# A change to a kernel

A Trainium2 kernel in Tile. Each change is traced through the code before it is run; then its result is given, and at the end why.

## The inputs

From the reference program:

~~~python
D_MODEL = 1024
BATCH = 1
SEQ = 1024
DEPTH = 2
EXPAND = 2
D_INNER = EXPAND * D_MODEL
N_HEADS = 8
HEAD_QK = D_MODEL // N_HEADS
HEAD_V = D_INNER // N_HEADS
QK_W = N_HEADS * HEAD_QK
CONV_K = 4
CHUNK = 64
NORM_EPS = 1e-6
N_MIXERS = 2
N_GDN = (DEPTH + 1) // 2
N_MLSTM = DEPTH // 2
GDN_IN = 2 * QK_W + 2 * D_INNER + 2 * N_HEADS
MLSTM_IN = 2 * QK_W + 3 * D_INNER + 2 * N_HEADS
kernel_name = 'hybrid_gdn_mlstm_interleaved'
_drawn_inputs = setup_inputs
def setup_inputs(seed: int = 0) -> dict:
    key = jax.random.key(seed)
    ks = jax.random.split(key, 16)
    nrm = jax.random.normal
    x = nrm(ks[0], (BATCH, SEQ, D_MODEL), jnp.float32)
    norm_w = 1.0 + 0.02 * nrm(ks[1], (DEPTH, D_MODEL), jnp.float32)
    final_norm_w = 1.0 + 0.02 * nrm(ks[2], (D_MODEL,), jnp.float32)
    gdn_w_in = nrm(ks[3], (N_GDN, D_MODEL, GDN_IN), jnp.float32) * D_MODEL ** -0.5
    gdn_conv_w = nrm(ks[4], (N_GDN, CONV_K, 2 * QK_W + D_INNER), jnp.float32) * CONV_K ** -0.5
    gdn_a_log = jnp.log(jax.random.uniform(ks[5], (N_GDN, N_HEADS), jnp.float32, 1.0, 16.0))
    dt = jnp.exp(jax.random.uniform(ks[6], (N_GDN, N_HEADS), jnp.float32, jnp.log(1e-3), jnp.log(1e-1)))
    gdn_dt_bias = dt + jnp.log(-jnp.expm1(-dt))
    gdn_norm_w = 1.0 + 0.02 * nrm(ks[7], (N_GDN, HEAD_V), jnp.float32)
    gdn_w_out = nrm(ks[8], (N_GDN, D_INNER, D_MODEL), jnp.float32) * D_INNER ** -0.5
    mlstm_w_in = nrm(ks[9], (N_MLSTM, D_MODEL, MLSTM_IN), jnp.float32) * D_MODEL ** -0.5
    mlstm_conv_w = nrm(ks[10], (N_MLSTM, CONV_K, 2 * QK_W), jnp.float32) * CONV_K ** -0.5
    mlstm_i_bias = 0.1 * nrm(ks[11], (N_MLSTM, N_HEADS), jnp.float32)
    mlstm_f_bias = jnp.linspace(3.0, 6.0, N_HEADS, dtype=jnp.float32)[None, :] + 0.1 * nrm(ks[12], (N_MLSTM, N_HEADS), jnp.float32)
    mlstm_norm_w = 1.0 + 0.02 * nrm(ks[13], (N_MLSTM, HEAD_V), jnp.float32)
    mlstm_w_out = nrm(ks[14], (N_MLSTM, D_INNER, D_MODEL), jnp.float32) * D_INNER ** -0.5
    return {'x': x, 'norm_w': norm_w, 'final_norm_w': final_norm_w,
            'gdn_w_in': gdn_w_in, 'gdn_conv_w': gdn_conv_w, 'gdn_a_log': gdn_a_log, 'gdn_dt_bias': gdn_dt_bias,
            'gdn_norm_w': gdn_norm_w, 'gdn_w_out': gdn_w_out,
            'mlstm_w_in': mlstm_w_in, 'mlstm_conv_w': mlstm_conv_w, 'mlstm_i_bias': mlstm_i_bias,
            'mlstm_f_bias': mlstm_f_bias, 'mlstm_norm_w': mlstm_norm_w, 'mlstm_w_out': mlstm_w_out}
def setup_inputs(seed=0):
    import zlib
    import numpy as np
    out = dict(_drawn_inputs(seed))
    spreads = {}
    factors = {'final_norm_w': 7.719, 'gdn_norm_w': 5.015, 'mlstm_i_bias': 64.0, 'mlstm_norm_w': 33.368}
    for name, (base, spread) in spreads.items():
        noise = np.random.default_rng([zlib.crc32(name.encode()), seed]).standard_normal(out[name].shape)
        drawn = base * np.exp(spread * noise) if base else spread * noise
        out[name] = __import__('jax').numpy.asarray(drawn.astype(out[name].dtype))
    for name, factor in factors.items():
        out[name] = (out[name] * factor).astype(out[name].dtype)
    return out
~~~

## The kernel

This version passes the check below.

~~~python
from contextlib import ExitStack
from itertools import chain
import concourse.bass as bass
import concourse.tile as tile
from concourse import mybir
from concourse.masks import make_identity
from concourse._compat import with_exitstack
F32 = mybir.dt.float32
F32R = mybir.dt.float32r
BF16 = mybir.dt.bfloat16
AF = mybir.ActivationFunctionType
ALU = mybir.AluOpType
AX = mybir.AxisListType
PSUM = bass.MemoryType.PSUM
P = 128
T = 1024
D = 1024
NT = T // P
KT = D // P
H = 8
DK = 128
DV = 256
ET = DV // P
QK = H * DK
DI = H * DV
EPS = 1e-6
NEG = -1e30
BLK = 32
NB = P // BLK
DIAG = BLK * P + BLK
HT = 4
QB, KB, SOLVE, F1, F2, F3 = 4, 3, 1, 3500, 3000, 2500
TH = HT * P
@with_exitstack
def hybrid_kernel(ctx, tc, x_in, norm_w, final_norm_w, gdn_w_in, gdn_conv_w, gdn_a_log, gdn_dt_bias, gdn_norm_w,
                  gdn_w_out, mlstm_w_in, mlstm_conv_w, mlstm_i_bias, mlstm_f_bias, mlstm_norm_w, mlstm_w_out, out):
    nc = tc.nc
    mm = nc.tensor.matmul
    V, A, G = nc.vector, nc.scalar, nc.gpsimd
    const = ctx.enter_context(tc.tile_pool(name="const", bufs=1))
    big = ctx.enter_context(tc.tile_pool(name="big", bufs=1))
    wp = ctx.enter_context(tc.tile_pool(name="wp", bufs=2))
    hp = ctx.enter_context(tc.tile_pool(name="hp", bufs=2))
    sp = ctx.enter_context(tc.tile_pool(name="sp", bufs=2))
    dp = ctx.enter_context(tc.tile_pool(name="dp", bufs=1, space=bass.MemoryType.DRAM))
    pw = ctx.enter_context(tc.tile_pool(name="pw", bufs=8, space=PSUM))
    banks = {"p": 2, "b": 2, "c": 2, "d": 2}
    def pwork(name, tag="b"):
        return pw.tile([P, 512], F32, tag=tag, bufs=banks[tag], name=name)
    x = [big.tile([P, D], F32, name=f"x{c}") for c in range(NT)]
    def load_w(src, name):
        raw = wp.tile([P, KT, src.shape[1]], F32, tag="wraw", bufs=2, name=f"{name}_raw")
        nc.sync.dma_start(raw, src.rearrange("(k p) n -> p k n", p=P))
        return raw
    for c in range(NT):
        nc.sync.dma_start(x[c], x_in[0, c * P:(c + 1) * P, :])
        if c == 0:
            nw0 = hp.tile([P, D], F32, tag="v", bufs=2, name="nw0")
            nc.sync.dma_start(nw0, norm_w[0].partition_broadcast(P))
        if c == HT - 1:
            wk0 = load_w(gdn_w_in[0][:, QK:QK + DK], "gk0")
            wg0 = load_w(gdn_w_in[0][:, 2 * QK + 2 * DI:2 * QK + 2 * DI + 2 * H], "ggate")
    ident = const.tile([P, P], F32, name="ident")
    make_identity(nc, ident)
    ones = const.tile([P, P], F32, name="ones")
    G.memset(ones, 1.0)
    tri = sp.tile([P, P], F32, tag="ghi", name="tri")
    G.affine_select(tri, ones, pattern=[[1, P]], compare_op=ALU.is_ge, fill=0.0, base=0, channel_multiplier=-1)
    tail = sp.tile([P, P], F32, tag="glo", name="tail")
    G.affine_select(tail, ones, pattern=[[-1, P]], compare_op=ALU.is_gt, fill=0.0, base=0, channel_multiplier=1)
    cmask = const.tile([P, P], F32, name="cmask")
    G.memset(cmask, 0.0)
    G.affine_select(cmask, cmask, pattern=[[1, P]], compare_op=ALU.is_ge, fill=NEG, base=0, channel_multiplier=-1)
    def block_mask(name, blocks):
        m = const.tile([P, P], F32, name=name)
        G.memset(m, 0.0)
        for j0, j1, i0, i1 in blocks:
            G.memset(m[:, i0:i1], 1.0)
            for base, step in ((-j0, 1), (j1 - 1, -1)):
                G.affine_select(m[:, i0:i1], m[:, i0:i1], pattern=[[0, i1 - i0]], compare_op=ALU.is_ge, fill=0.0,
                                base=base, channel_multiplier=step)
        return m
    dmask = block_mask("dmask", [(b, b + BLK, b, b + BLK) for b in range(0, P, BLK)])
    mhalf = const.tile([P, 8], F32, name="mhalf")
    G.memset(mhalf, -0.5)
    phalf = const.tile([P, 8], F32, name="phalf")
    G.memset(phalf, 0.5)
    junk_o = const.tile([P, DV], BF16, name="junk_o")
    def columns(src_rows, n, name):
        rows = sp.tile([n, P], F32, tag="w", name=f"{name}_rows")
        nc.sync.dma_start(rows, src_rows)
        ps = pwork(f"{name}_ps", "d")
        nc.tensor.transpose(ps[:, :n], rows, ident[:n, :n])
        cols = const.tile([P, n], F32, name=name)
        V.tensor_copy(cols, ps[:, :n])
        return cols
    gcw = columns(gdn_conv_w[0].rearrange("t (c p) -> (t c) p", p=P), 4 * 32, "gcw")
    mcw = columns(mlstm_conv_w[0].rearrange("t (c p) -> (t c) p", p=P), 4 * 16, "mcw")
    gnw = columns(gdn_norm_w[0].rearrange("(e p) -> e p", p=P), ET, "gnw")
    mnw = columns(mlstm_norm_w[0].rearrange("(e p) -> e p", p=P), ET, "mnw")
    alog = const.tile([P, H], F32, name="alog")
    nc.sync.dma_start(alog, gdn_a_log[0].partition_broadcast(P))
    dtb = const.tile([P, H], F32, name="dtb")
    nc.sync.dma_start(dtb, gdn_dt_bias[0].partition_broadcast(P))
    ibias = const.tile([P, H], F32, name="ibias")
    nc.sync.dma_start(ibias, mlstm_i_bias[0].partition_broadcast(P))
    fbias = const.tile([P, H], F32, name="fbias")
    nc.sync.dma_start(fbias, mlstm_f_bias[0].partition_broadcast(P))
    h_hi = big.tile([P, KT, T], F32R, name="h_hi")
    h_lo = big.tile([P, KT, T], F32R, name="h_lo")
    def rstd_of(c, name):
        s2 = sp.tile([P, 2], F32, tag="s2", bufs=4, name=f"{name}_s2")
        ss = sp.tile([P, 1], F32, tag="ss", bufs=8, name=f"{name}_ss")
        for i in range(2):
            junk = sp.tile([P, 512], BF16, tag="xs", bufs=2, name=f"{name}_sq{i}")
            A.activation(junk, x[c][:, i * 512:(i + 1) * 512], AF.Square, accum_out=s2[:, i:i + 1])
        V.tensor_tensor(ss, s2[:, 0:1], s2[:, 1:2], ALU.add)
        V.tensor_scalar(ss, ss, 1.0 / D, EPS, ALU.mult, ALU.add)
        G.tensor_tensor(ss, ss, mhalf[:, :1], ALU.pow)
        return ss
    def load_row(src, name):
        t = wp.tile([P, D], F32, tag="wraw", bufs=2, name=name)
        nc.sync.dma_start(t, src.partition_broadcast(P))
        return t
    def prenorm(layer, nw):
        for c in range(NT):
            rstd = rstd_of(c, f"n{layer}_{c}")
            dst = slice(c * P, (c + 1) * P)
            for i in range(2):
                ps = pwork(f"hT{layer}_{c}_{i}", "bc"[i] if layer == 0 else "b").rearrange("p (k t) -> p k t", k=4)
                hn = hp.tile([P, 512], F32, tag="acc", bufs=3, name=f"hn{layer}_{c}_{i}")
                s = slice(i * 512, (i + 1) * 512)
                if i:
                    G.tensor_tensor(hn, x[c][:, s], nw[:, s], ALU.mult)
                    A.activation(hn, hn, AF.Copy, scale=rstd)
                else:
                    V.scalar_tensor_tensor(hn, x[c][:, s], rstd, nw[:, s], ALU.mult, ALU.mult)
                for k in range(4):
                    nc.tensor.transpose(ps[:, k, :], hn[:, k * P:(k + 1) * P], ident)
                ks = slice(i * 4, i * 4 + 4)
                A.copy(h_hi[:, ks, dst], ps)
                V.tensor_tensor(h_lo[:, ks, dst], ps, h_hi.bitcast(F32)[:, ks, dst], ALU.subtract)
    def split(raw, name):
        shape = list(raw.shape)
        hi = wp.tile(shape, F32R, tag="ws_hi", bufs=3, name=f"{name}_hi")
        lo = wp.tile(shape, F32R, tag="ws_lo", bufs=3, name=f"{name}_lo")
        A.copy(hi, raw)
        G.tensor_tensor(lo, raw, hi.bitcast(F32), ALU.subtract)
        return hi, lo
    def proj(w, c0, name, sink, raw=None):
        raw = load_w(w[:, c0:c0 + P], name) if raw is None else raw
        parts = [split(raw[:, kh * 4:kh * 4 + 4, :], f"{name}_{kh}") for kh in range(2)]
        for half in range(2):
            yield from proj_half(parts, name, half, sink)
    def proj_half(parts, name, half, sink):
        ps = pwork(f"{name}_ps{half}", "p")
        ts = slice(half * TH, (half + 1) * TH)
        for k in range(KT):
            hi, lo = parts[k // 4]
            for i, (w_, h_) in enumerate(((hi, h_hi), (hi, h_lo), (lo, h_hi))):
                mm(ps, w_[:, k % 4, :], h_[:, k, ts], start=k == 0 and i == 0, stop=k == KT - 1 and i == 2)
            if k == KT - 1:
                sink(half, ps)
            yield 640
    def proj_t(w, c0, n, name):
        res = []
        for _ in proj(w, c0, name, lambda half, ps: res.append(ps)):
            pass
        return res
    def conv_silu(cw, ntile, tl, dst, name):
        col = lambda tap: cw[:, tap * ntile + tl:tap * ntile + tl + 1]
        last = sp.tile([P, 3], F32, tag="last", bufs=3, name=f"{name}_last")
        def sink(half, ps):
            d_ = dst(half)
            A.activation(d_, ps, AF.Copy, scale=col(3))
            if half == 0:
                V.tensor_copy(last, ps[:, TH - 3:])
            for d in (1, 2, 3):
                V.scalar_tensor_tensor(d_[:, d:], ps[:, :TH - d], col(3 - d), d_[:, d:], ALU.mult, ALU.add)
                if half:
                    V.scalar_tensor_tensor(d_[:, :d], last[:, 3 - d:], col(3 - d), d_[:, :d], ALU.mult, ALU.add)
            A.activation(d_, d_, AF.Silu)
        return sink
    def conv_qk(w, cw, ntile, h, st, name, raws={}):
        for nm, c0, tl in (("k", QK + h * DK, H + h), ("q", h * DK, h)):
            st[nm] = []
            def dst(half):
                st[nm].append(hp.tile([P, TH], F32, tag=nm, bufs=QB, name=f"{name}{nm}T{h}_{half}"))
                return st[nm][half]
            yield from proj(w, c0, f"{name}{nm}{h}", conv_silu(cw, ntile, tl, dst, f"{name}{nm}{h}"), raws.get(nm))
    def load_wout(w, h, nw, name):
        res = []
        for e in range(ET):
            r0 = h * DV + e * P
            hi = wp.tile([P, D], F32R, tag=f"wo_hi{e}", bufs=1, name=f"{name}_hi{e}")
            lo = wp.tile([P, D], F32R, tag=f"wo_lo{e}", bufs=1, name=f"{name}_lo{e}")
            for s in range(0, D, 512):
                raw = wp.tile([P, 512], F32, tag="woraw", bufs=2, name=f"{name}_{e}_{s}")
                nc.sync.dma_start(raw, w[r0:r0 + P, s:s + 512])
                A.activation(hi[:, s:s + 512], raw, AF.Copy, scale=nw[:, e:e + 1])
                V.scalar_tensor_tensor(lo[:, s:s + 512], raw, nw[:, e:e + 1], hi.bitcast(F32)[:, s:s + 512], ALU.mult,
                                       ALU.subtract)
            res.append((hi, lo))
        return res
    def gate_and_out(g, gate, wo, c, tag, name):
        gp = pwork(f"{name}_gp", "d")
        for e in range(ET):
            nc.tensor.transpose(gp[:, e * P:(e + 1) * P], g[:, e * P:(e + 1) * P], ident)
        g3 = g.rearrange("p (e t) -> p e t", e=ET)
        V.tensor_tensor(g3, gp[:, :DV].rearrange("p (e t) -> p e t", e=ET),
                        gate[c // HT][:, :, c % HT * P:(c % HT + 1) * P], ALU.mult)
        ghi = sp.tile([P, ET, P], F32R, tag="ghi", name=f"{name}_ghi")
        glo = sp.tile([P, ET, P], F32R, tag="glo", name=f"{name}_glo")
        A.copy(ghi, g3)
        V.tensor_tensor(glo, g3, ghi.bitcast(F32), ALU.subtract)
        yield
        for s in range(0, D, 512):
            ps = pwork(f"{name}_out{s}", tag)
            n = 0
            for e in range(ET):
                hi, lo = wo[e]
                for a, b in ((ghi, hi), (ghi, lo), (glo, hi)):
                    mm(ps, a[:, e, :], b[:, s:s + 512], start=n == 0, stop=n == 3 * ET - 1)
                    n += 1
            V.tensor_tensor(x[c][:, s:s + 512], x[c][:, s:s + 512], ps, ALU.add)
            yield
    def rms_factor(o_ps, extra, name):
        r = sp.tile([P, 1], F32, tag="r", bufs=4, name=f"{name}_r")
        A.activation(junk_o, o_ps[:, :DV], AF.Square, accum_out=r)
        V.scalar_tensor_tensor(r, r, 1.0 / DV, extra, ALU.mult, ALU.add)
        G.tensor_tensor(r, r, mhalf[:, :1], ALU.pow)
        return r
    def log1p_exp_neg_abs(t, name):
        z, s, s2, p = (sp.tile([P, H * NT], F32, tag=t, bufs=n, name=f"{name}_{t}") for t, n in
                       (("t", 1), ("xs", 2), ("sqr", 1), ("td", 1)))
        V.scalar_tensor_tensor(z, t, -1.0, t, ALU.mult, ALU.max)
        A.activation(z, z, AF.Exp, scale=-1.0)
        V.tensor_scalar(s, z, 2.0, None, ALU.add)
        V.reciprocal(s, s)
        V.tensor_tensor(s, s, z, ALU.mult)
        V.tensor_tensor(s2, s, s, ALU.mult)
        V.tensor_scalar(p, s2, 1.0 / 17, None, ALU.mult)
        for n in (15, 13, 11, 9, 7, 5, 3):
            V.scalar_tensor_tensor(p, p, 1.0 / n, s2, ALU.add, ALU.mult)
        V.scalar_tensor_tensor(p, p, 1.0, s, ALU.add, ALU.mult)
        V.tensor_scalar(p, p, 2.0, None, ALU.mult)
        return p
    hc = lambda t: t.rearrange("p (h c) -> p h c", c=NT)
    prenorm(0, nw0)
    def gate_columns(raw, name):
        n = 2 * H
        wg = sp.tile([P, KT, 2 * n], F32R, tag="nd", bufs=1, name=f"{name}_w")
        A.copy(wg[:, :, :n], raw)
        V.tensor_tensor(wg[:, :, n:], raw, wg.bitcast(F32)[:, :, :n], ALU.subtract)
        gt_ps = pwork(f"{name}_t")
        for half in range(2):
            ps = pwork(f"{name}_ps{half}", "p")
            for k in range(KT):
                for i, h_ in enumerate((h_hi, h_lo)):
                    mm(ps[:2 * n, :], wg[:, k, :], h_[:, k, half * TH:(half + 1) * TH], start=k == 0 and i == 0,
                       stop=k == KT - 1 and i == 1)
            row = hp.tile([2 * n, TH], F32, tag="acc", bufs=3, name=f"{name}_row{half}")
            A.copy(row, ps[:2 * n, :])
            for c in range(HT):
                c_ = (half * HT + c) * 2 * n
                nc.tensor.transpose(gt_ps[:, c_:c_ + 2 * n], row[:, c * P:(c + 1) * P], ident[:2 * n, :2 * n])
        parts = gt_ps[:, :NT * 2 * n].rearrange("p (c n) -> p n c", c=NT)
        res = sp.tile([P, n, NT], F32, tag="td", bufs=1, name=f"{name}_c")
        V.tensor_copy(res, parts[:, :n, :])
        V.tensor_tensor(res, res, parts[:, n:, :], ALU.add)
        return res
    NG = H * NT
    gt = gate_columns(wg0, "ggate")
    gk = lambda name: const.tile([P, H * NT], F32, name=name)
    a_t, beta = gk("a_t"), gk("beta")
    V.tensor_tensor(hc(a_t), gt[:, :H, :], dtb.unsqueeze(2).to_broadcast([P, H, NT]), ALU.add)
    A.activation(hc(beta), gt[:, H:, :], AF.Exp, scale=-1.0)
    V.tensor_scalar(beta, beta, 1.0, None, ALU.add)
    V.reciprocal(beta, beta)
    lp = log1p_exp_neg_abs(a_t, "sp")
    V.scalar_tensor_tensor(a_t, a_t, 0.0, lp, ALU.max, ALU.add)
    A.activation(alog, alog, AF.Exp)
    V.scalar_tensor_tensor(hc(a_t), hc(a_t), -1.0, alog.unsqueeze(2).to_broadcast([P, H, NT]), ALU.mult, ALU.mult)
    gcs, nlam, ekd, dec = gk("gcs"), gk("nlam"), gk("ekd"), gk("dec")
    cum = pwork("cum")
    mm(cum[:, :NG], tri, a_t, start=True, stop=True)
    mm(cum[:, NG:2 * NG], tail, a_t, start=True, stop=True)
    mm(cum[:, 2 * NG:3 * NG], ones, a_t, start=True, stop=True)
    V.tensor_copy(gcs, cum[:, :NG])
    A.activation(nlam, cum[:, :NG], AF.Exp)
    V.tensor_scalar(nlam, nlam, -1.0, None, ALU.mult)
    A.activation(ekd, cum[:, NG:2 * NG], AF.Exp)
    A.activation(dec, cum[:, 2 * NG:3 * NG], AF.Exp)
    gr_ps = pwork("gr_ps")
    nc.tensor.transpose(gr_ps[:NG, :P], gcs, ident)
    gr_sb = sp.tile([NG, P], F32, tag="rr", bufs=1, name="gr_sb")
    V.tensor_copy(gr_sb, gr_ps[:NG, :P])
    g_dram = dp.tile([H, T], F32, name="g_dram")
    nc.sync.dma_start(g_dram.rearrange("h (c t) -> (h c) t", t=P), gr_sb)
    def to_tokens(t, v, e, name):
        vp = pwork(name)
        for c in range(HT):
            nc.tensor.transpose(vp[:, c * P:(c + 1) * P], t[:, c * P:(c + 1) * P], ident)
        A.copy(v[:, :, e * P:(e + 1) * P], vp.rearrange("p (c d) -> p c d", c=HT))
    def gdn_v(h, st):
        st["vt"], st["v"] = {}, []
        for e in range(ET):
            def dst(half):
                t = st["vt"][e, half] = hp.tile([P, TH], F32, tag="acc", bufs=3, name=f"gvT{h}_{e}_{half}")
                return t
            yield from proj(gdn_w_in[0], 2 * QK + h * DV + e * P, f"gv{h}_{e}",
                            conv_silu(gcw, 32, 2 * H + 2 * h + e, dst, f"gv{h}_{e}"))
    def gdn_v_tokens(h, st, half):
        v = hp.tile([P, HT, DV], F32, tag="v", bufs=2, name=f"gv{h}_h{half}")
        st["v"].append(v)
        for e in range(ET):
            to_tokens(st["vt"][e, half], v, e, f"gvp{h}_{e}_{half}")
        G.tensor_tensor(v, v, st["irk"][:, half * HT:half * HT + HT].unsqueeze(2).to_broadcast([P, HT, DV]), ALU.mult)
    def gdn_z(h, st, e):
        raw = load_w(gdn_w_in[0][:, 2 * QK + DI + h * DV + e * P:][:, :P], f"gzp{h}_{e}")
        parts = [split(raw[:, kh * 4:kh * 4 + 4, :], f"gzp{h}_{e}_{kh}") for kh in range(2)]
        def sink(half, ps):
            if e == 0:
                st["gate"].append(hp.tile([P, ET, TH], F32, tag="gate", bufs=2, name=f"gz{h}_{half}"))
            A.activation(st["gate"][half][:, e, :], ps, AF.Silu)
        return [proj_half(parts, f"gzp{h}_{e}", half, sink) for half in range(2)]
    def gdn_prepare(h, st):
        sk = sp.tile([P, NT], F32, tag="sk", name=f"sk{h}")
        sq = sp.tile([P, NT], F32, tag="sq", name=f"sq{h}")
        b = sp.tile([P, NT], F32, tag="b", name=f"b{h}")
        irk = sp.tile([P, NT], F32, tag="irk", name=f"irk{h}")
        eq = sp.tile([P, NT], F32, tag="eq", name=f"eq{h}")
        nb = sp.tile([P, NT], F32, tag="nb", name=f"nb{h}")
        nd = sp.tile([NB * NT, BLK, BLK], F32, tag="nd", bufs=1, name=f"nd{h}")
        st.update(b=b, eq=eq, irk=irk, kd=[], at=[], nt=[], tt=[], nd=nd, gate=[])
        for half in range(2):
            q, k = st["q"][half], st["k"][half]
            g0 = h * NT + half * HT
            hs, gs = slice(half * HT, half * HT + HT), slice(g0, g0 + HT)
            for nm, t, s in (("k", k, sk), ("q", q, sq)):
                tp = pwork(f"tp{nm}{h}_{half}")
                for c in range(HT):
                    nc.tensor.transpose(tp[:, c * P:(c + 1) * P], t[:, c * P:(c + 1) * P], ident)
                junk = sp.tile([P, TH], F32, tag="sqr", bufs=1, name=f"sqr{nm}{h}_{half}")
                A.activation(junk, tp, AF.Square)
                V.tensor_reduce(s[:, hs], junk.rearrange("p (c d) -> p c d", c=HT), AX.X, ALU.add)
                if nm == "k":
                    kd = hp.tile([P, HT, P], F32, tag="kd", bufs=KB, name=f"kd{h}_{half}")
                    V.tensor_tensor(kd, tp.rearrange("p (c d) -> p c d", c=HT),
                                    ekd[:, gs].unsqueeze(2).to_broadcast([P, HT, P]), ALU.mult)
                    st["kd"].append(kd)
            V.tensor_scalar(sk[:, hs], sk[:, hs], EPS, None, ALU.add)
            V.reciprocal(b[:, hs], sk[:, hs])
            V.tensor_tensor(b[:, hs], b[:, hs], beta[:, gs], ALU.mult)
            V.tensor_scalar(nb[:, hs], b[:, hs], -1.0, None, ALU.mult)
            G.tensor_tensor(irk[:, hs], sk[:, hs], phalf[:, :HT], ALU.pow)
            V.tensor_scalar(eq[:, hs], sq[:, hs], 1e-6, EPS * DK, ALU.add, ALU.mult)
            grow_b = hp.tile([P, TH], F32, tag="rowb", bufs=1, name=f"growb{h}_{half}")
            nc.sync.dma_start(grow_b, g_dram[h, half * TH:(half + 1) * TH].partition_broadcast(P))
            at = hp.tile([P, HT, P], F32, tag="at", bufs=3, name=f"at{h}_{half}")
            nt = hp.tile([P, HT, P], F32, tag="nt", bufs=2, name=f"nt{h}_{half}")
            for c in range(HT):
                V.scalar_tensor_tensor(at[:, c, :], grow_b[:, c * P:(c + 1) * P], gcs[:, g0 + c:g0 + c + 1],
                                       cmask, ALU.subtract, ALU.min)
            A.activation(at, at, AF.Exp)
            for c2 in range(0, HT, 2):
                gq = pwork(f"gq{h}_{half}_{c2}").rearrange("p (c n i) -> p c n i", c=2, n=2)
                for c in range(2):
                    s_ = slice((c2 + c) * P, (c2 + c + 1) * P)
                    mm(gq[:, c, 0, :], k[:, s_], k[:, s_], start=True, stop=True)
                    mm(gq[:, c, 1, :], k[:, s_], q[:, s_], start=True, stop=True)
                for c in range(2):
                    cc = c2 + c
                    V.scalar_tensor_tensor(nt[:, cc, :], gq[:, c, 0, :], nb[:, half * HT + cc:half * HT + cc + 1],
                                           at[:, cc, :], ALU.mult, ALU.mult)
                V.tensor_tensor(at[:, c2:c2 + 2, :], gq[:, :, 1, :], at[:, c2:c2 + 2, :], ALU.mult)
            st["at"].append(at)
            st["nt"].append(nt)
            nt_dram = dp.tile([HT, NB * DIAG], F32, tag="nt", bufs=2, name=f"nt_dram{h}_{half}")
            nc.sync.dma_start(nt_dram[:, :P * P].rearrange("c (p i) -> p c i", i=P), nt)
            diag = nt_dram.rearrange("c (b r) -> c b r", r=DIAG)[:, :, :BLK * P]
            diag = diag.rearrange("c b (j i) -> c b j i", i=P)[:, :, :, :BLK]
            for c in range(HT):
                p0 = (half * HT + c) * NB
                nc.sync.dma_start(nd[p0:p0 + NB], diag[c])
            A.activation(grow_b, grow_b, AF.Exp)
            G.tensor_tensor(q, q, grow_b, ALU.mult)
            yield 3500
    def gdn_solve(h, st):
        nd = st["nd"]
        for j in range(1, BLK - 1):
            n = BLK - 1 - j
            pr = sp.tile([NB * NT, BLK * BLK // 4], F32, tag="xs", bufs=2, name=f"pr{h}_{j}")
            pr = pr[:, :j * n].rearrange("p (c r) -> p c r", c=j)
            V.tensor_tensor(pr, nd[:, :j, j:j + 1].to_broadcast([NB * NT, j, n]),
                            nd[:, j:j + 1, j + 1:].to_broadcast([NB * NT, j, n]), ALU.mult)
            V.tensor_tensor(nd[:, :j, j + 1:], nd[:, :j, j + 1:], pr, ALU.add)
            yield
        G.memset(nd.rearrange("p c r -> p (c r)")[:, ::BLK + 1], 1.0)
        st["tb"] = dp.tile([2, HT, P, BLK], F32, tag="tb", bufs=2, name=f"tb_dram{h}")
        nc.sync.dma_start(st["tb"].rearrange("h c (b j) i -> (h c b) (j i)", j=BLK), nd.rearrange("p c r -> p (c r)"))
    def gdn_merge(h, st, half):
        if True:
            nt = st["nt"][half]
            td = sp.tile([P, HT, BLK], F32, tag="td", bufs=1, name=f"td{h}_{half}")
            nc.sync.dma_start(td, st["tb"][half].rearrange("c p i -> p c i"))
            tt = hp.tile([P, HT, P], F32, tag="tt", bufs=2, name=f"tt{h}_{half}")
            V.tensor_tensor(tt.rearrange("p c (b i) -> p c b i", i=BLK),
                            td.unsqueeze(2).to_broadcast([P, HT, NB, BLK]),
                            dmask.rearrange("p (b i) -> p b i", i=BLK).unsqueeze(1).to_broadcast([P, HT, NB, BLK]),
                            ALU.mult)
            t_ = sp.tile([P, HT, 64], F32, tag="t", bufs=1, name=f"t{h}_{half}")
            V.transpose(t_[:64], tt[:64, :, :64])
            V.transpose(t_[64:96, :, :BLK], td[64:96])
            def level(name, n, tag, products):
                ps = pwork(f"{name}{h}_{half}", tag)[:, :HT * n].rearrange("p (c i) -> p c i", c=HT)
                for c in range(HT):
                    for o, l, r in products:
                        mm(ps[o:o + n, c, :], l(c), r(c), start=True, stop=True)
                return ps
            def copies(dst, src):
                for i, (d, s) in enumerate(zip(dst, src)):
                    (V.tensor_copy if i else A.copy)(d, s)
            xp = level("xp", 32, "b", [(32, lambda c: nt[:32, c, 32:64], lambda c: t_[:32, c, :32]),
                                       (96, lambda c: nt[64:96, c, 96:], lambda c: t_[64:96, c, :32])])
            xs = sp.tile([P, HT, 32], F32, tag="xs", bufs=2, name=f"xs{h}_{half}")
            copies((xs[32:64], xs[96:]), (xp[32:64], xp[96:]))
            yield 250
            yp = level("yp", 32, "b", [(32, lambda c: tt[32:64, c, 32:64], lambda c: xs[32:64, c, :]),
                                       (0, lambda c: xs[32:64, c, :], lambda c: tt[32:64, c, 32:64]),
                                       (64, lambda c: xs[96:, c, :], lambda c: tt[96:, c, 96:])])
            copies((t_[32:64, :, :32], tt[:32, :, 32:64], tt[64:96, :, 96:]), (yp[32:64], yp[:32], yp[64:96]))
            yield 550
            xp = level("xl", 64, "b", [(64, lambda c: nt[:64, c, 64:], lambda c: t_[:64, c, :])])
            xs = sp.tile([P, HT, 64], F32, tag="xs", bufs=2, name=f"xls{h}_{half}")
            A.copy(xs[64:], xp[64:])
            yield 430
            yp = level("yl", 64, "b", [(0, lambda c: xs[64:, c, :], lambda c: tt[64:, c, 64:])])
            A.copy(tt[:64, :, 64:], yp[:64])
            st["tt"].append(tt)
            yield 430
    def gdn_scan(h, st, wo, pump, opened):
        S = out_ = None
        def more():
            if out_ is None:
                pump(1300)
            else:
                next(out_)
        for c in range(NT):
            half, cc = divmod(c, HT)
            q, k = st["q"][half], st["k"][half]
            s_ = slice(cc * P, (cc + 1) * P)
            col = lambda t: t[:, h * NT + c:h * NT + c + 1]
            v = st["v"][half][:, cc, :]
            if S is None:
                rr = v
            else:
                ks = pwork(f"ks{h}_{c}", "c")
                mm(ks[:, :DV], k[:, s_], S, start=True, stop=True)
                rr = sp.tile([P, DV], F32, tag="rr", bufs=1, name=f"rr{h}_{c}")
                V.scalar_tensor_tensor(rr, ks[:, :DV], col(nlam), v, ALU.mult, ALU.add)
                more()
            yp = pwork(f"y{h}_{c}", "c")
            mm(yp[:, :DV], st["tt"][half][:, cc, :], rr, start=True, stop=True)
            w = sp.tile([P, DV], F32, tag="w", name=f"w{h}_{c}")
            A.activation(w, yp[:, :DV], AF.Copy, scale=st["b"][:, c:c + 1])
            more()
            Sn = None
            if c < NT - 1:
                spn = pwork(f"sn{h}_{c}", "c")
                mm(spn[:, :DV], st["kd"][half][:, cc, :], w, start=True, stop=True)
                Sn = sp.tile([P, DV + 1], F32, tag="S", name=f"S{h}_{c}")[:, :DV]
                if S is None:
                    V.tensor_copy(Sn, spn[:, :DV])
                else:
                    V.scalar_tensor_tensor(Sn, S, col(dec), spn[:, :DV], ALU.mult, ALU.add)
            op = pwork(f"o{h}_{c}", "c")
            if S is not None:
                mm(op[:, :DV], q[:, s_], S, start=True, stop=False)
            mm(op[:, :DV], st["at"][half][:, cc, :], w, start=S is None, stop=True)
            S = Sn
            r = rms_factor(op, st["eq"][:, c:c + 1], f"g{h}_{c}")
            A.activation(v, op[:, :DV], AF.Copy, scale=r)
            if c == HT - 1:
                opened.add("mid")
            pump(F1)
            out_ = gate_and_out(v, st["gate"], wo, c, "p" if h == H - 1 else "d", f"go{h}_{c}")
            next(out_)
            pump(F2)
        opened.add("end")
        pump(F3)
        next(out_)
        next(out_)
    def gdn_head(h, st, raws={}):
        yield from conv_qk(gdn_w_in[0], gcw, 32, h, st, "g", raws)
        v, prep = gdn_v(h, st), gdn_prepare(h, st)
        step = [None]
        def solve(n):
            for _ in range(n):
                if step[0] is not None and next(step[0], 0) == 0:
                    step[0] = None
        def run(it, n):
            for _ in range(n):
                yield next(it)
                solve(SOLVE)
        yield from run(v, 4)
        yield next(prep)
        yield "mid"
        yield from run(v, 4)
        yield next(prep)
        step[0] = gdn_solve(h, st)
        yield from run(v, 24)
        gdn_v_tokens(h, st, 0)
        yield 450
        z0 = gdn_z(h, st, 0)
        yield from run(z0[0], 8)
        solve(99)
        yield "end"
        gdn_v_tokens(h, st, 1)
        yield 450
        yield from z0[1]
        z1 = gdn_z(h, st, 1)
        m0, m1 = gdn_merge(h, st, 0), gdn_merge(h, st, 1)
        zs = chain(z1[0], z1[1])
        for m in (m0, m1):
            for u in m:
                yield u
                for _ in range(2):
                    yield next(zs)
        yield from zs
    with tc.manual_schedule(engines={mybir.EngineType.PE}):
        st = {}
        for _ in gdn_head(0, st, {"k": wk0}):
            pass
        for h in range(H):
            nst, opened = {}, set()
            head = gdn_head(h + 1, nst) if h < H - 1 else iter(())
            held = [None, 0]
            def pump(ns):
                held[1] += ns
                while held[1] > 0:
                    if held[0] is not None and held[0] not in opened:
                        held[1] = 0
                        return
                    u = next(head, None)
                    if u is None:
                        return
                    held[0] = u if isinstance(u, str) else None
                    held[1] -= 0 if held[0] else u
            if h == 0:
                wo = load_wout(gdn_w_out[0], h, gnw, f"gwo{h}")
            gdn_scan(h, st, wo, pump, opened)
            if h < H - 1:
                wo = load_wout(gdn_w_out[0], h + 1, gnw, f"gwo{h + 1}")
            pump(1e9)
            st = nst
    prenorm(1, load_row(norm_w[1], "nw1"))
    MG = 2 * QK + 3 * DI
    w1 = mlstm_w_in[0]
    mt_ = gate_columns(load_w(w1[:, MG:MG + 2 * H], "mgate"), "mgate")
    ig, lf = gk("ig"), gk("lf")
    V.tensor_tensor(hc(ig), mt_[:, :H, :], ibias.unsqueeze(2).to_broadcast([P, H, NT]), ALU.add)
    V.tensor_tensor(hc(lf), mt_[:, H:, :], fbias.unsqueeze(2).to_broadcast([P, H, NT]), ALU.add)
    lp = log1p_exp_neg_abs(lf, "ls")
    V.scalar_tensor_tensor(lf, lf, 0.0, lp, ALU.min, ALU.subtract)
    rp = pwork("rp")
    nc.tensor.transpose(rp[:NG, :P], ig, ident)
    nc.tensor.transpose(rp[:NG, P:2 * P], lf, ident)
    igr, lfr, b_r, m_r, mx = (sp.tile([NG, P], F32, tag=t, bufs=n, name=f"row{i}") for i, (t, n) in
                              enumerate((("w", 2), ("w", 2), ("ghi", 2), ("glo", 2), ("rr", 1))))
    V.tensor_copy(igr, rp[:NG, :P])
    V.tensor_copy(lfr, rp[:NG, P:2 * P])
    V.tensor_tensor_scan(b_r, ones[:NG, :], lfr, 0.0, ALU.mult, ALU.add)
    V.tensor_tensor_scan(m_r, lfr, igr, NEG, ALU.add, ALU.max)
    ep = pwork("ep")
    nc.tensor.transpose(ep[:1, :NG], b_r[:, P - 1:P], ident[:NG, :NG])
    nc.tensor.transpose(ep[:1, NG:2 * NG], m_r[:, P - 1:P], ident[:NG, :NG])
    er = hp.tile([1, 2 * NG], F32, tag="acc", bufs=3, name="er")
    V.tensor_copy(er, ep[:1, :2 * NG])
    me = sp.tile([1, NG], F32, tag="me", bufs=1, name="me")
    G.memset(me, 0.0)
    for h in range(H):
        o = h * NT
        V.tensor_tensor_scan(me[:, o + 1:o + NT], er[:, o:o + NT - 1], er[:, NG + o:NG + o + NT - 1], 0.0, ALU.add,
                             ALU.max)
    mc = pwork("mc")
    nc.tensor.transpose(mc[:NG, :1], me, ident[:1, :1])
    mp = sp.tile([NG, 1], F32, tag="mp", bufs=1, name="mp")
    V.tensor_copy(mp, mc[:NG, :1])
    V.scalar_tensor_tensor(m_r, b_r, mp, m_r, ALU.add, ALU.max)
    V.tensor_tensor(igr, igr, b_r, ALU.subtract)
    V.tensor_tensor(b_r, b_r, m_r, ALU.subtract)
    A.activation(lfr, b_r, AF.Exp, bias=mp)
    A.activation(mx, igr, AF.Exp, bias=b_r[:, P - 1:P])
    A.activation(m_r, m_r, AF.Exp, scale=-1.0)
    m_dram = dp.tile([2, NG, P], F32, name="m_dram")
    nc.sync.dma_start(m_dram[0], b_r)
    nc.sync.dma_start(m_dram[1], lfr)
    mrow = m_dram.rearrange("n (h c) t -> n h (c t)", c=NT)
    alpha, wkey, em = gk("alpha"), gk("wkey"), gk("em")
    for src, dst, scale in ((igr, alpha, 1.0), (mx, wkey, DK ** -0.5), (m_r, em, 1.0)):
        tp = pwork(f"cols_{dst.name}")
        nc.tensor.transpose(tp[:, :NG], src, ident[:NG, :NG])
        V.tensor_scalar(dst, tp[:, :NG], scale, None, ALU.mult)
    def mlstm_project(h):
        st = {"v": []}
        for _ in conv_qk(w1, mcw, 16, h, st, "m"):
            pass
        for half in range(2):
            va = hp.tile([P, HT, DV + 1], F32, tag="v", bufs=2, name=f"mv{h}_h{half}")
            G.memset(va[:, :, DV:DV + 1], 1.0)
            st["v"].append(va)
        for e in range(ET):
            ps = proj_t(w1, 2 * QK + h * DV + e * P, P, f"mv{h}_{e}")
            for half in range(2):
                t = hp.tile([P, TH], F32, tag="acc", bufs=3, name=f"mvT{h}_{e}_{half}")
                A.copy(t, ps[half])
                to_tokens(t, st["v"][half], e, f"mvp{h}_{e}_{half}")
        return st
    def mlstm_gate(h, st):
        st["gate"] = gate = [hp.tile([P, ET, TH], F32, tag="gate", bufs=2, name=f"mg{h}_{half}") for half in range(2)]
        for e in range(ET):
            ps = proj_t(w1, 2 * QK + DI + h * DV + e * P, P, f"mog{h}_{e}")
            for half in range(2):
                A.activation(gate[half][:, e, :], ps[half], AF.Sigmoid)
            ps = proj_t(w1, 2 * QK + 2 * DI + h * DV + e * P, P, f"mz{h}_{e}")
            for half in range(2):
                sz = hp.tile([P, TH], F32, tag="acc", bufs=3, name=f"msz{h}_{e}_{half}")
                A.activation(sz, ps[half], AF.Silu)
                V.tensor_tensor(gate[half][:, e, :], gate[half][:, e, :], sz, ALU.mult)
    def mlstm_prepare(h, st):
        st.update(kd=[], at=[], int=[])
        for half in range(2):
            q, k = st["q"][half], st["k"][half]
            hs = slice(half * TH, (half + 1) * TH)
            g0 = h * NT + half * HT
            rho_b = hp.tile([P, TH], F32, tag="rowb", bufs=1, name=f"rhob{h}_{half}")
            nc.sync.dma_start(rho_b, mrow[0, h, hs].partition_broadcast(P))
            int_b = hp.tile([P, TH], F32, tag="tt", bufs=2, name=f"intb{h}_{half}")
            nc.sync.dma_start(int_b, mrow[1, h, hs].partition_broadcast(P))
            tp = pwork(f"mtp{h}_{half}")
            for c in range(HT):
                nc.tensor.transpose(tp[:, c * P:(c + 1) * P], k[:, c * P:(c + 1) * P], ident)
            kd = hp.tile([P, HT, P], F32, tag="kd", bufs=KB, name=f"mkd{h}_{half}")
            V.tensor_tensor(kd, tp.rearrange("p (c d) -> p c d", c=HT),
                            wkey[:, g0:g0 + HT].unsqueeze(2).to_broadcast([P, HT, P]), ALU.mult)
            at = hp.tile([P, HT, P], F32, tag="at", bufs=3, name=f"mat{h}_{half}")
            for c in range(HT):
                V.scalar_tensor_tensor(at[:, c, :], rho_b[:, c * P:(c + 1) * P], alpha[:, g0 + c:g0 + c + 1], cmask,
                                       ALU.add, ALU.min)
            A.activation(at, at, AF.Exp)
            gp_ = pwork(f"mg{h}_{half}").rearrange("p (c i) -> p c i", c=HT)
            for c in range(HT):
                s_ = slice(c * P, (c + 1) * P)
                mm(gp_[:, c, :], k[:, s_], q[:, s_], start=True, stop=True)
            V.scalar_tensor_tensor(at, gp_, DK ** -0.5, at, ALU.mult, ALU.mult)
            V.tensor_tensor(q, q, int_b, ALU.mult)
            st["kd"].append(kd)
            st["at"].append(at)
            st["int"].append(int_b)
    def mlstm_scan(h, st, wo):
        S = None
        for c in range(NT):
            half, cc = divmod(c, HT)
            q = st["q"][half]
            s_ = slice(cc * P, (cc + 1) * P)
            va = st["v"][half][:, cc, :]
            op = pwork(f"mo{h}_{c}", "c")
            if S is not None:
                mm(op[:, :DV + 1], q[:, s_], S, start=True, stop=False)
            mm(op[:, :DV + 1], st["at"][half][:, cc, :], va, start=S is None, stop=True)
            if c < NT - 1:
                spn = pwork(f"msn{h}_{c}", "c")
                mm(spn[:, :DV + 1], st["kd"][half][:, cc, :], va, start=True, stop=True)
                Sn = sp.tile([P, DV + 1], F32, tag="S", name=f"mS{h}_{c}")
                if S is None:
                    V.tensor_copy(Sn, spn[:, :DV + 1])
                else:
                    last = (cc + 1) * P
                    V.scalar_tensor_tensor(Sn, S, st["int"][half][:, last - 1:last], spn[:, :DV + 1], ALU.mult, ALU.add)
                S = Sn
            den = sp.tile([P, 1], F32, tag="den", bufs=4, name=f"den{h}_{c}")
            nq = sp.tile([P, 1], F32, tag="nq", bufs=4, name=f"nq{h}_{c}")
            V.tensor_copy(nq, op[:, DV:DV + 1])
            V.scalar_tensor_tensor(den, nq, -1.0, nq, ALU.mult, ALU.max)
            V.tensor_tensor(den, den, em[:, h * NT + c:h * NT + c + 1], ALU.max)
            V.scalar_tensor_tensor(den, den, EPS, den, ALU.mult, ALU.mult)
            r = rms_factor(op, den, f"m{h}_{c}")
            g = sp.tile([P, DV], F32, tag="xs", bufs=2, name=f"mo{h}_{c}_g")
            A.activation(g, op[:, :DV], AF.Copy, scale=r)
            for _ in gate_and_out(g, st["gate"], wo, c, "p" if h == H - 1 else "d", f"mo{h}_{c}"):
                pass
    st = mlstm_project(0)
    mlstm_prepare(0, st)
    for h in range(H):
        mlstm_gate(h, st)
        wo = load_wout(mlstm_w_out[0], h, mnw, f"mwo{h}")
        mlstm_scan(h, st, wo)
        if h < H - 1:
            st = mlstm_project(h + 1)
            mlstm_prepare(h + 1, st)
    fw = load_row(final_norm_w, "fw")
    for c in range(NT):
        rstd = rstd_of(c, f"f{c}")
        V.scalar_tensor_tensor(x[c], x[c], rstd, fw, ALU.mult, ALU.mult)
        nc.sync.dma_start(out[0, c * P:(c + 1) * P, :], x[c])
_INS = ['x', 'norm_w', 'final_norm_w', 'gdn_w_in', 'gdn_conv_w', 'gdn_a_log', 'gdn_dt_bias', 'gdn_norm_w', 'gdn_w_out',
        'mlstm_w_in', 'mlstm_conv_w', 'mlstm_i_bias', 'mlstm_f_bias', 'mlstm_norm_w', 'mlstm_w_out']
_OUTS = [((1, T, D), 'float32')]
def kernel(**inputs):
    import numpy as _np
    import concourse.bacc as _bacc
    from concourse.bass_utils import run_bass_kernel_spmd as _run
    nc = _bacc.Bacc("TRN2", target_bir_lowering=False, num_devices=1, dynamic_dma_scratch_size=1024)
    arrays, args = {}, []
    for name in _INS:
        a = _np.ascontiguousarray(inputs[name])
        arrays[f"in_{name}_dram"] = a
        args.append(nc.dram_tensor(f"in_{name}_dram", a.shape, mybir.dt.from_np(a.dtype), kind="ExternalInput").ap())
    for i, (shape, dtype) in enumerate(_OUTS):
        dt = mybir.dt.from_np(_np.dtype(dtype))
        args.append(nc.dram_tensor(f"out_{i}_dram", shape, dt, kind="ExternalOutput").ap())
    with tile.TileContext(nc, schedule_with_timeline_sim=True) as tc:
        hybrid_kernel(tc, *args)
    r = _run(nc, [arrays], core_ids=[0])
    return r.results[0]["out_0_dram"]
~~~

## The check

Each version is built for the chip and then run in the instruction-level simulator with its race detector on. The run must end, and the outputs must be finite and agree with the reference within bounds. A version can fail by a data race, a semaphore race, a deadlock, NaN or inf, wrong values, a read of memory that it has not written, or a refusal by the build. The simulator fills memory that was never written with NaN and refuses most reads of bytes that still belong to an earlier tile. Tile gives a tile its slot at its first write; tiles of one tag take their slots in the order in which the code first writes them, while other ready work may be reordered; a deadlock over slots is found when the kernel is built. The race detector takes semaphore waits and drains, with what follows from them, as order. Queue order serves between TensorE's matmuls and transposes, except in the row-tile case below; on another engine it does not order a compute instruction's write after an earlier compute instruction's read, whatever the distance. It also counts as data races, when nothing orders them, two engines on one PSUM bank and 32-partition quadrant, reads included; two matmuls from different row tiles of one tiling mode into one bank and quadrant; and two Pool instructions in which different Q7 cores both read or both write the same 16 partitions, the cores being counted from each operand's start partition. A wait on an engine's compute instruction covers its earlier compute instructions. Most reads of SBUF or PSUM bytes last written under another tensor's name are refused, padding included.

## Change 1, to the kernel above

~~~diff
--- before.py
+++ after.py
@@ -29,7 +29,8 @@
 NB = P // BLK
 DIAG = BLK * P + BLK
 HT = 4
-QB, KB, SOLVE, F1, F2, F3 = 4, 3, 1, 3500, 3000, 2500
+HP, ZM, AHEAD = 0, 2, 20000
+QB, KB, SOLVE, F1, F2, F3 = 4, 3, 1, 3200, 2800, 2500
 TH = HT * P
 @with_exitstack
 def hybrid_kernel(ctx, tc, x_in, norm_w, final_norm_w, gdn_w_in, gdn_conv_w, gdn_a_log, gdn_dt_bias, gdn_norm_w,
@@ -349,6 +350,7 @@
                     V.tensor_tensor(kd, tp.rearrange("p (c d) -> p c d", c=HT),
                                     ekd[:, gs].unsqueeze(2).to_broadcast([P, HT, P]), ALU.mult)
                     st["kd"].append(kd)
+                yield 450
             V.tensor_scalar(sk[:, hs], sk[:, hs], EPS, None, ALU.add)
             V.reciprocal(b[:, hs], sk[:, hs])
             V.tensor_tensor(b[:, hs], b[:, hs], beta[:, gs], ALU.mult)
@@ -374,6 +376,8 @@
                     V.scalar_tensor_tensor(nt[:, cc, :], gq[:, c, 0, :], nb[:, half * HT + cc:half * HT + cc + 1],
                                            at[:, cc, :], ALU.mult, ALU.mult)
                 V.tensor_tensor(at[:, c2:c2 + 2, :], gq[:, :, 1, :], at[:, c2:c2 + 2, :], ALU.mult)
+                if c2 == 0:
+                    yield 900
             st["at"].append(at)
             st["nt"].append(nt)
             nt_dram = dp.tile([HT, NB * DIAG], F32, tag="nt", bufs=2, name=f"nt_dram{h}_{half}")
@@ -385,7 +389,7 @@
                 nc.sync.dma_start(nd[p0:p0 + NB], diag[c])
             A.activation(grow_b, grow_b, AF.Exp)
             G.tensor_tensor(q, q, grow_b, ALU.mult)
-            yield 3500
+            yield 900
     def gdn_solve(h, st):
         nd = st["nd"]
         for j in range(1, BLK - 1):
@@ -439,13 +443,17 @@
             A.copy(tt[:64, :, 64:], yp[:64])
             st["tt"].append(tt)
             yield 430
-    def gdn_scan(h, st, wo, pump, opened):
-        S = out_ = None
-        def more():
-            if out_ is None:
+    def gdn_scan(h, st, wo, pump, opened, last):
+        S, outs = None, {}
+        def out(c):
+            if c in outs:
+                next(outs[c], None)
+            elif not last:
                 pump(1300)
-            else:
-                next(out_)
+        def start(c):
+            g = st["v"][c // HT][:, c % HT, :]
+            outs[c] = gate_and_out(g, st["gate"], wo, c, "p" if last else "d", f"go{h}_{c}")
+            next(outs[c])
         for c in range(NT):
             half, cc = divmod(c, HT)
             q, k = st["q"][half], st["k"][half]
@@ -458,58 +466,72 @@
                 ks = pwork(f"ks{h}_{c}", "c")
                 mm(ks[:, :DV], k[:, s_], S, start=True, stop=True)
                 rr = sp.tile([P, DV], F32, tag="rr", bufs=1, name=f"rr{h}_{c}")
-                V.scalar_tensor_tensor(rr, ks[:, :DV], col(nlam), v, ALU.mult, ALU.add)
-                more()
+                with tc.high_priority(offset=HP):
+                    V.scalar_tensor_tensor(rr, ks[:, :DV], col(nlam), v, ALU.mult, ALU.add)
+                out(c - 2 if last else c - 1)
             yp = pwork(f"y{h}_{c}", "c")
             mm(yp[:, :DV], st["tt"][half][:, cc, :], rr, start=True, stop=True)
             w = sp.tile([P, DV], F32, tag="w", name=f"w{h}_{c}")
-            A.activation(w, yp[:, :DV], AF.Copy, scale=st["b"][:, c:c + 1])
-            more()
+            with tc.high_priority(offset=HP):
+                A.activation(w, yp[:, :DV], AF.Copy, scale=st["b"][:, c:c + 1])
+            if not last:
+                out(c - 1)
+            elif c:
+                start(c - 1)
             Sn = None
             if c < NT - 1:
                 spn = pwork(f"sn{h}_{c}", "c")
                 mm(spn[:, :DV], st["kd"][half][:, cc, :], w, start=True, stop=True)
                 Sn = sp.tile([P, DV + 1], F32, tag="S", name=f"S{h}_{c}")[:, :DV]
-                if S is None:
-                    V.tensor_copy(Sn, spn[:, :DV])
-                else:
-                    V.scalar_tensor_tensor(Sn, S, col(dec), spn[:, :DV], ALU.mult, ALU.add)
+                with tc.high_priority(offset=HP):
+                    if S is None:
+                        V.tensor_copy(Sn, spn[:, :DV])
+                    else:
+                        V.scalar_tensor_tensor(Sn, S, col(dec), spn[:, :DV], ALU.mult, ALU.add)
             op = pwork(f"o{h}_{c}", "c")
             if S is not None:
                 mm(op[:, :DV], q[:, s_], S, start=True, stop=False)
             mm(op[:, :DV], st["at"][half][:, cc, :], w, start=S is None, stop=True)
             S = Sn
-            r = rms_factor(op, st["eq"][:, c:c + 1], f"g{h}_{c}")
-            A.activation(v, op[:, :DV], AF.Copy, scale=r)
+            with tc.high_priority(offset=HP):
+                r = rms_factor(op, st["eq"][:, c:c + 1], f"g{h}_{c}")
+                A.activation(v, op[:, :DV], AF.Copy, scale=r)
             if c == HT - 1:
                 opened.add("mid")
-            pump(F1)
-            out_ = gate_and_out(v, st["gate"], wo, c, "p" if h == H - 1 else "d", f"go{h}_{c}")
-            next(out_)
-            pump(F2)
-        opened.add("end")
-        pump(F3)
-        next(out_)
-        next(out_)
+            if last:
+                out(c - 1)
+            else:
+                pump(F1)
+                start(c)
+                if c == NT - 1:
+                    opened.add("end")
+                pump(F2)
+        if last:
+            out(NT - 2)
+            start(NT - 1)
+        out(NT - 1)
+        out(NT - 1)
     def gdn_head(h, st, raws={}):
         yield from conv_qk(gdn_w_in[0], gcw, 32, h, st, "g", raws)
         v, prep = gdn_v(h, st), gdn_prepare(h, st)
-        step = [None]
+        steps = []
         def solve(n):
             for _ in range(n):
-                if step[0] is not None and next(step[0], 0) == 0:
-                    step[0] = None
+                if steps and next(steps[0], 0) == 0:
+                    steps.pop()
         def run(it, n):
             for _ in range(n):
                 yield next(it)
                 solve(SOLVE)
         yield from run(v, 4)
-        yield next(prep)
-        yield "mid"
-        yield from run(v, 4)
-        yield next(prep)
-        step[0] = gdn_solve(h, st)
-        yield from run(v, 24)
+        for half in range(2):
+            for i in range(4):
+                yield next(prep)
+                yield from run(v, 2)
+            if half == 0:
+                yield "mid"
+        steps.append(gdn_solve(h, st))
+        yield from run(v, 12)
         gdn_v_tokens(h, st, 0)
         yield 450
         z0 = gdn_z(h, st, 0)
@@ -518,42 +540,49 @@
         yield "end"
         gdn_v_tokens(h, st, 1)
         yield 450
-        yield from z0[1]
         z1 = gdn_z(h, st, 1)
-        m0, m1 = gdn_merge(h, st, 0), gdn_merge(h, st, 1)
-        zs = chain(z1[0], z1[1])
-        for m in (m0, m1):
-            for u in m:
+        zs = chain(z0[1], z1[0], z1[1])
+        yield from run(zs, ZM)
+        yield "merge"
+        for half in range(2):
+            for u in gdn_merge(h, st, half):
                 yield u
-                for _ in range(2):
-                    yield next(zs)
+                yield from run(zs, 2)
         yield from zs
     with tc.manual_schedule(engines={mybir.EngineType.PE}):
-        st = {}
-        for _ in gdn_head(0, st, {"k": wk0}):
+        sts = [{} for _ in range(H)]
+        heads = [gdn_head(h, sts[h], {"k": wk0} if h == 0 else {}) for h in range(H)]
+        at = [0]
+        held = [None, 0]
+        def pump(ns, opened, upto):
+            held[1] += ns
+            while held[1] > 0 and at[0] <= upto:
+                if held[0] is not None and held[0] not in opened:
+                    held[1] = 0
+                    return
+                u = next(heads[at[0]], None)
+                if u is None:
+                    at[0] += 1
+                    continue
+                held[0] = u if isinstance(u, str) else None
+                held[1] -= 0 if held[0] else u
+        opened = {"mid", "end"}
+        pump(1e9, opened, 0)
+        held[0] = held[1] = 0
+        rest = heads[0]
+        at[0] = 1
+        held[:] = [None, 0]
+        pump(AHEAD, set(), 1)
+        for _ in rest:
             pass
+        wo = load_wout(gdn_w_out[0], 0, gnw, "gwo0")
         for h in range(H):
-            nst, opened = {}, set()
-            head = gdn_head(h + 1, nst) if h < H - 1 else iter(())
-            held = [None, 0]
-            def pump(ns):
-                held[1] += ns
-                while held[1] > 0:
-                    if held[0] is not None and held[0] not in opened:
-                        held[1] = 0
-                        return
-                    u = next(head, None)
-                    if u is None:
-                        return
-                    held[0] = u if isinstance(u, str) else None
-                    held[1] -= 0 if held[0] else u
-            if h == 0:
-                wo = load_wout(gdn_w_out[0], h, gnw, f"gwo{h}")
-            gdn_scan(h, st, wo, pump, opened)
+            opened = {"merge"}
+            gdn_scan(h, sts[h], wo, lambda ns: pump(ns, opened, h + 1), opened, h == H - 1)
             if h < H - 1:
                 wo = load_wout(gdn_w_out[0], h + 1, gnw, f"gwo{h + 1}")
-            pump(1e9)
-            st = nst
+                pump(1e9, opened, h + 1)
+                held[1] = 0
     prenorm(1, load_row(norm_w[1], "nw1"))
     MG = 2 * QK + 3 * DI
     w1 = mlstm_w_in[0]
~~~

### Trace

1. Hunks in the diff's order.
 - Constants: `HP, ZM, AHEAD = 0, 2, 20000`; `F1, F2` become 3200 and 2800.
 - `gdn_prepare`: one yield per half becomes four (450, 450, 900, 900). Tags touched across the suspensions include `kd`, `at`, `nt`, `rowb`, `sqr`, PSUM `b`.
 - `gdn_scan`: a `last` flag, a dictionary `outs`, `tc.high_priority(offset=HP)` round the serial chain. PSUM tags `c`, and `d` or `p` for the output.
 - `gdn_head`: the step list, interleaving of `v` with `prep`, `z1` called before `z0[1]` is consumed, a new marker `"merge"`. Tags `ws_hi`, `ws_lo`, `wraw`, PSUM `p`.
 - Driver: all heads made beforehand, a shared `pump`, head 1 pumped for `AHEAD` before the rest of head 0.

2. `gdn_prepare` yields. For each half: `yield 450` twice inside the k/q loop, `yield 900` after `c2 == 0`, `yield 900` at the end. That is four, and `for i in range(4): yield next(prep)` twice makes eight, so `next(prep)` never meets the generator's end. The `v` units are 4 + 8×2 + 12 = 32. `gdn_v` gives 2 values of e × 2 halves × 8 = 32. The counts agree.

3. Does anything read the v tokens before `irk` exists? `gdn_v_tokens(h, st, 0)` comes after both prepare halves, and these write `irk[:, hs]` for both halves. `gdn_solve` is appended only after the eighth prepare step, so `nd` is complete by then. It has 30 yields: 12 `v` units and 8 units of `run(z0[0], 8)` take 20, and `solve(99)` finishes it, including the write of `st["tb"]`. In `solve`, `next(steps[0], 0) == 0` pops at exhaustion; a bare `yield` gives None, which is not 0. This closes.

4. Do vT tiles on `acc` (bufs 3) hold up? Four are made per head: (0,0), (0,1), (1,0), (1,1). The fourth needs a slot, and (0,0) is read by `to_tokens` only at `gdn_v_tokens(h, st, 0)`, which is traced after all 32 `v` units. The units of e=1, half=1 are the last 8; their sink writes the fourth tile on ScalarE and VectorE. The following PE work is the transposes of (0,0) and (1,0), which do not need the fourth tile, so the PE passes on and frees (0,0). The half-1 sink's read of `ps` only delays one `p` bank. `z0[0]` needs a `p` bank; the other one is free of it after the (1,0) sink. This closes by the PE's position.

5. The driver's first trip. `opened = {"mid", "end"}`, `pump(1e9, opened, 0)`. Head 0 runs through "mid" and "end", both in the set. After "end": `gdn_v_tokens(h, st, 1)`, then `z1 = gdn_z(h, st, 1)`, which is an ordinary function, so it loads and splits at the call. Then `zs = chain(z0[1], z1[0], z1[1])` and `run(zs, ZM)` with ZM = 2: `z0[1]` runs k = 0 and k = 1 only. Then `yield "merge"`; `held[0]` is "merge", not in `opened`, and the pump returns. At this point `z0[1]` is an open accumulation group in a `p` bank, with k = 2..7 not yet issued and its sink not yet traced.

6. Next: `rest = heads[0]`, `at[0] = 1`, `held[:] = [None, 0]`, `pump(AHEAD, set(), 1)`. Head 1 begins with `conv_qk`, each unit 640. After 31 units 19840 has been spent and 160 is left; the 32nd brings it to −480. `conv_qk` has 2 × 2 × 8 = 32 units, so all of head 1's k and q projections are traced here, before `for _ in rest: pass`. The region is `tc.manual_schedule(engines={mybir.EngineType.PE})`, so by its name TensorE work keeps the traced order: `z0[1]` k=0,1, then 32 units of head 1, then `z0[1]` k=2..7.

7. Question: do the PSUM `p` banks allow that? `banks["p"]` is 2. First writes in tag order: `gzp0_0_ps0` (bank A), `gzp0_0_ps1` (bank B, left open), `gk1_ps0`, `gk1_ps1`, `gq1_ps0`, and so on. `gk1_ps0` takes A after the Silu of `z0[0]`. `gk1_ps1` needs a bank. If A is freed by `conv_silu`'s sink on `gk1_ps0`, A can be used again, should the allocator take any free slot of the tag. If slots go in strict rotation, `gk1_ps1` needs B, which is released only by the sink of `z0[1]` at k = 7, later on the PE. A free pool is described for the scheduler, so this place alone is not conclusive; the weights need a separate count.

8. The weight parts. `ws_hi` and `ws_lo` have bufs=3. First writes in tag order at the critical point:
 - `gzp0_0_0`: slot 0
 - `gzp0_0_1`: slot 1
 - `gzp0_1_0`: slot 2
 - `gzp0_1_1`: must wait
 - `gk1_0`, `gk1_1`: after it.
 
 Readers: `gzp0_0_0` is read by `hi, lo = parts[k // 4]` for k = 0..3 of both halves. `z0[1]` k = 2 and 3 lie after head 1's units on the PE. `gzp0_0_1` is read at k = 4..7 of `z0[1]`, also later. `gzp0_1_0` is read by `z1[0]` and `z1[1]`, later still. So no slot of `ws_hi` is free when `gzp0_1_1` asks for its one, whichever allocation policy is used.

9. What waits then? The copy `A.copy(hi, raw)` of `gzp0_1_1` waits for `z0[1]` k = 3. `gk1_0` follows it in tag order; and even if it could go ahead, all three slots are held by tiles whose last readers come after it. Head 1's first matmul, `mm(ps, w_[:, k % 4, :], ...)` at k = 0, reads `gk1_0`. On the PE that matmul precedes `z0[1]` k = 2. The cycle: `gk1_0` needs a `ws_hi` slot; the slot needs `z0[1]` k = 3 (or later); that matmul is behind head 1's k = 0; head 1's k = 0 needs `gk1_0`.

10. Could ScalarE or Pool reordering break it? No: the obstacle is the count of slots against PE order, not an engine's own order. Could the pump be empty at this place? `at[0] <= upto` is 1 <= 1, `held[0]` is None, `held[1]` is 20000, so it runs. The earlier code consumed all of `z0[1]` before `z1` and started head 1 only after head 0 had ended, so no such overlap existed.

11. Remaining places. The later heads pass "merge", since `opened = {"merge"}`, and consume `zs` within one head: `z1_1` waits for `z0[1]` k = 3, which then comes before any reader of `z1_1`. That closes. `k` and `q` with QB = 4 hold two heads. In the `last` scan, `start(c - 1)` and three `out` calls follow the two output yields of `gate_and_out`; `next(..., None)` tolerates the end. `high_priority(offset=0)`: its effect inside the builder is not printed.

12. Weighing: the cycle of steps 8 and 9 holds on every schedule that keeps the PE order, and it comes at build time before any value or race can be judged. The expected outcome is a slot deadlock found when the kernel is built.

Verdict before the run: it deadlocks (chance of passing: 4 in 100).

### Result

The version deadlocked.

~~~text
DeadlockException: Deadlock detected!
Tile gwo1_1_0_2267 (needed by I-2268, InstDMACopy from kernel.py::200) is waiting for a slot of tag 'woraw' of pool 'wp' (bufs=2); all of that tag's slots are held by gwo1_0_0_2257, gwo1_0_512_2261.
Tile gwo1_hi0_2255 (needed by I-2259, InstActivation from kernel.py::201) is waiting for a slot of tag 'wo_hi0' of pool 'wp' (bufs=1); all of that tag's slots are held by gwo0_hi0_1417.
Tile growb1_1_1757 (needed by I-1758, InstDMACopy from kernel.py::361) is waiting for a slot of tag 'rowb' of pool 'hp' (bufs=1); all of that tag's slots are held by growb1_0_1534.
Tile gq1_raw_1173 (needed by I-1174, InstDMACopy from kernel.py::54) is waiting for a slot of tag 'wraw' of pool 'wp' (bufs=2); all of that tag's slots are held by gk1_raw_1096, gzp0_1_raw_1078.
Tile gzp0_1_1_hi_1084 (needed by I-1086, InstTensorCopy from kernel.py::148) is waiting for a slot of tag 'ws_hi' of pool 'wp' (bufs=3); all of that tag's slots are held by gzp0_0_0_hi_972, gzp0_0_1_hi_976, gzp0_1_0_hi_1080.
Tile t0_1_1328 (needed by I-1330, InstStreamTranspose from kernel.py::418) is waiting for a slot of tag 't' of pool 'sp' (bufs=1); all of that tag's slots are held by t0_0_1253.
If the tiles on a line above must be live at the same time, raise bufs= for their tag or give some of them another tag.
  line 752, in kernel: with tile.TileContext(nc, schedule_with_timeline_sim=True) as tc:
~~~

## Trying a fix

Steps 8 and 9 found it: `gzp0_1_1_hi` waits for a `ws_hi` slot held by `gzp0_0_0_hi`, `gzp0_0_1_hi` and `gzp0_1_0_hi`. `z0[1]` must end, and `z1` must be split after "merge", so that no weights span head 1's 32 units.

~~~diff
--- before.py
+++ after.py
@@ -30,5 +30,5 @@
 DIAG = BLK * P + BLK
 HT = 4
-HP, ZM, AHEAD = 0, 2, 20000
+HP, ZM, AHEAD = 0, 8, 20000
 QB, KB, SOLVE, F1, F2, F3 = 4, 3, 1, 3200, 2800, 2500
 TH = HT * P
@@ -541,8 +541,8 @@
         gdn_v_tokens(h, st, 1)
         yield 450
+        yield from run(z0[1], ZM)
+        yield "merge"
         z1 = gdn_z(h, st, 1)
-        zs = chain(z0[1], z1[0], z1[1])
-        yield from run(zs, ZM)
-        yield "merge"
+        zs = chain(z1[0], z1[1])
         for half in range(2):
             for u in gdn_merge(h, st, half):
~~~

At "merge" all eight units of `z0[1]` are issued, so head 1's k and q projections find the `ws_hi`, `ws_lo` and `p` slots coming free, and `z1` splits after them. The eight yields of two merges take 2 units each, exactly the 16 in `zs`. No tile is added. A second fault in the reshaped scan or the interleaved prepare could still show, though the slot counts for `acc`, `at`, `kd` and `gate` close. Chance of passing: 88 in 100.

The patched version passed the check.

The run confirms that with `z0[1]` finished and `z1` split after "merge" the slots close; the two edits were not tested apart, and the patched version was not run on a chip. It cures the fault. `AHEAD` keeps its 32 units before the merges. Given up, in every head, are the six units of `z0[1]` and the early split of `z1` that the change had put beyond or before "merge".

## Why change 1 failed

The rule is Tile's: slots of a tag go out in written order and return after the last reader. `tc.manual_schedule` fixes the traced TensorE order, so a held slot cannot be freed by a matmul that stands behind the one waiting for it. Before the change, head 0 was traced to its end before head 1 began, and `yield from z0[1]` came before the call that made `z1`.

On a chip. The build stops while the instructions are being ordered, so no program exists and nothing reaches a chip.

The trace in hindsight. Steps 5, 6, 8 and 9 decided it. The counts hold: 31 × 640 = 19840, 32 `conv_qk` units, 30 solve yields.

Step 11 is false where it says "three `out` calls": after `start`, each `gate_and_out` gets two. Inside the loop of the last scan they are `out(c - 1)` in the same trip and `out(c - 2 if last else c - 1)` in the next. `gate_and_out` has three yields, and `start` takes the first, so two suffice.

Step 7 left the `p` banks open, because its answer turned on the slot policy. The message lists no tag `p`, and the patched version no longer leaves a group open there, so neither run settles it. Step 11 also left `tc.high_priority` open. The patched version passes with those calls in place, which shows that they do no harm to correctness here and nothing of their effect on the order.

To carry over. When a change lets other matmuls be traced between the units of a suspended piece of work, count, for each tag that both need, the slots that the suspended work still holds against the fixed TensorE order. Count in it the tiles written early by a plain function call, as the weight parts of `z1` were here.
